# A change to a kernel

A Trainium2 kernel in raw Bass. Each change is traced through the code before it is run; then its result is given, and at the end why.

## The inputs

From the reference program:

~~~python
D_MODEL = 1024
BATCH = 1
SEQ = 512
DEPTH = 2
N_EVEN = (DEPTH + 1) // 2
N_ODD = DEPTH // 2
ALPHA = (2 * DEPTH) ** 0.25
BETA = (8 * DEPTH) ** -0.25
LN_EPS = 1e-5
MLSTM_HEADS = 4
RET_HEADS = 4
HEAD_DIM = D_MODEL // 8
MLSTM_W = MLSTM_HEADS * HEAD_DIM
RET_W = RET_HEADS * HEAD_DIM
CHUNK = 128
CONV_WIDTH = 4
IN0_SPLITS = (MLSTM_W, 2 * MLSTM_W, 3 * MLSTM_W, 4 * MLSTM_W,
              4 * MLSTM_W + MLSTM_HEADS, 4 * MLSTM_W + 2 * MLSTM_HEADS,
              4 * MLSTM_W + 2 * MLSTM_HEADS + RET_W,
              4 * MLSTM_W + 2 * MLSTM_HEADS + 2 * RET_W,
              4 * MLSTM_W + 2 * MLSTM_HEADS + 3 * RET_W)
IN0_COLS = 4 * MLSTM_W + 2 * MLSTM_HEADS + 4 * RET_W
DIL_HEADS = 8
DIL_DH = D_MODEL // 16
DIL_W = DIL_HEADS * DIL_DH
DIL_CONFIGS = ((128, 1), (512, 4), (2048, 16))
IN1_COLS = len(DIL_CONFIGS) * 3 * DIL_W
N_EXPERTS = 32
N_GROUPS = 4
EXPERTS_PER_GROUP = N_EXPERTS // N_GROUPS
TOP_K = 2
D_EXPERT = D_MODEL // 4
MOE_BLOCK = 128
def setup_inputs(seed: int = 0) -> dict:
    key = jax.random.key(seed)
    ks = jax.random.split(key, 18)
    f32 = jnp.float32
    def nrm(k, shape, scale):
        return jax.random.normal(k, shape, f32) * scale
    return {
        "x": nrm(ks[0], (BATCH, SEQ, D_MODEL), 1.0),
        "w_in_even": nrm(ks[1], (N_EVEN, D_MODEL, IN0_COLS), D_MODEL ** -0.5),
        "i_bias": nrm(ks[2], (N_EVEN, MLSTM_HEADS), 0.1),
        "f_bias": jnp.linspace(3.0, 6.0, MLSTM_HEADS)[None] + nrm(ks[3], (N_EVEN, MLSTM_HEADS), 0.1),
        "conv_w": nrm(ks[4], (N_EVEN, CONV_WIDTH, 2 * MLSTM_W), CONV_WIDTH ** -0.5),
        "conv_b": nrm(ks[5], (N_EVEN, 2 * MLSTM_W), 0.02),
        "mlstm_norm_g": 1.0 + nrm(ks[6], (N_EVEN, MLSTM_W), 0.02),
        "ret_norm_g": 1.0 + nrm(ks[7], (N_EVEN, RET_W), 0.02),
        "w_out_even": nrm(ks[8], (N_EVEN, MLSTM_W + RET_W, D_MODEL), (MLSTM_W + RET_W) ** -0.5 * BETA),
        "w_in_odd": nrm(ks[9], (N_ODD, D_MODEL, IN1_COLS), D_MODEL ** -0.5),
        "w_out_odd": nrm(ks[10], (N_ODD, DIL_W, D_MODEL), DIL_W ** -0.5 * BETA),
        "router_w": nrm(ks[11], (D_MODEL, N_EXPERTS), D_MODEL ** -0.5),
        "router_bias": nrm(ks[12], (N_EXPERTS,), 0.01),
        "w_gate": nrm(ks[13], (DEPTH, N_EXPERTS, D_MODEL, D_EXPERT), D_MODEL ** -0.5),
        "w_up": nrm(ks[14], (DEPTH, N_EXPERTS, D_MODEL, D_EXPERT), D_MODEL ** -0.5),
        "w_down": nrm(ks[15], (DEPTH, N_EXPERTS, D_EXPERT, D_MODEL), D_EXPERT ** -0.5 * BETA),
        "ln_g": 1.0 + nrm(ks[16], (DEPTH, 2, D_MODEL), 0.02),
        "ln_b": nrm(ks[17], (DEPTH, 2, D_MODEL), 0.02),
    }
def setup_inputs(seed=0):
    import zlib
    import numpy as np
    out = dict(_drawn_inputs(seed))
    spreads = {}
    factors = {'i_bias': 200.0, 'conv_b': 3.12, 'ret_norm_g': 3.468}
    for name, (base, spread) in spreads.items():
        noise = np.random.default_rng([zlib.crc32(name.encode()), seed]).standard_normal(out[name].shape)
        drawn = base * np.exp(spread * noise) if base else spread * noise
        out[name] = __import__('jax').numpy.asarray(drawn.astype(out[name].dtype))
    for name, factor in factors.items():
        out[name] = (out[name] * factor).astype(out[name].dtype)
    return out
~~~

## The kernel

This version passes the check below. Parts that the changes do not touch are left out, as marked.

~~~python
import concourse.bass as bass
from concourse import mybir
from contextlib import ExitStack, contextmanager
class Count:
    def __init__(self, eng, name="count"):
        self.eng, self.reg = eng, eng.alloc_register(name)
    def wait(self, sem, value, met):
        self.eng.reg_mov(self.reg, value)
        value = self.eng.snap(self.reg)
        self.eng.wait_ge(met, 1)
        self.eng.wait_ge(sem, value)
class Order:
# ... lines 13 to 15 left out
    def __call__(self, ins, plain=False):
# ... lines 17 to 24 left out
    def rolled(self, i, per_iter, iters):
# ... lines 26 to 29 left out
        self.loop, self.n = None, start + per_iter * iters
def trunk(nc, x, w_in_even, i_bias, f_bias, conv_w, conv_b, mlstm_norm_g, ret_norm_g, w_out_even,
# ... lines 32 to 36 left out
    P = 128
    T, D = x.shape[1], x.shape[2]
    NT, KT = T // P, D // P
# ... lines 40 to 46 left out
    NFIX = 9
    TRIP = 6
    NCOL = NFIX + 3 * TRIP + 3
# ... lines 50 to 64 left out
    with ctx:
        KB = 1024
        BASE = 20 * KB
        class Zone:
            def __init__(self, start, size):
                self.at, self.end = start, start + size
            def take(self, name, shape, dt):
                n = 1
                for s in shape[1:]:
                    n *= s
                n *= 2 if dt == bf16 else 4
                t = nc.alloc_sbuf_tensor_at(name, shape, dt, offset=self.at)
                self.at += (n + 31) // 32 * 32
                assert self.at <= self.end, name
                return t
        spare = Zone(4 * KB, 12 * KB)
        lnab = spare.take("lnab", [P, 2, D], f32)
        xs = spare.take("xs", [P, D], f32)
        router_z = Zone(12 * KB, 4 * KB)
# ... lines 84 to 86 left out
        low = Zone(BASE - 4 * KB, KB)
# ... lines 88 to 93 left out
        const = Zone(BASE, 18 * KB)
# ... lines 95 to 98 left out
        before = const.take("before", [P, P], bf16)
# ... lines 100 to 112 left out
        rwg1 = Zone(const.at + KB, KB).take("rwg1", [P, KT, E], f32)
        router_z = Zone(const.at, KB)
# ... lines 115 to 118 left out
        cwr = Zone(const.at, 4 * KB).take("cwr", [5, D], f32)
        lngb_z = Zone(const.at, 8 * KB)
# ... lines 121 to 123 left out
        lngb_z = Zone(const.at, 8 * KB)
        sc = [[lngb_z.take(f"sc{i}{b}", [P, T], f32) for b in range(2)] for i in range(2)]
        lngb_z = Zone(const.at, 8 * KB)
        dd1 = lngb_z.take("dd1", [P, 1280], f32)
        mbd = lngb_z.take("mbd", [P, NT, P], f32)
        wdx = Zone(const.at, 8 * KB).take("wdx", [P, 2, D], f32)
# ... lines 130 to 137 left out
        h = Zone(BASE + 18 * KB, 16 * KB).take("h", [P, NT, D], f32)
        wgx = Zone(BASE + 18 * KB, 16 * KB).take("wgx", [P, 2, KT, F], f32)
        z = Zone(BASE + 18 * KB, 16 * KB)
        pt = [z.take(f"pt{i}", [P, 1280], f32) for i in range(2)]
        dd = [z.take("dd0", [P, 1280], f32), dd1]
        XZ = BASE + 34 * KB
        z = Zone(XZ, 32 * KB)
        xt_hi = z.take("xt_hi", [P, KT, T], f32r)
        xt_lo = z.take("xt_lo", [P, KT, T], f32r)
        R = BASE + 66 * KB
        z = Zone(R, 48 * KB)
        raw = [z.take(f"raw{i}", [P, 4, C], f32) for i in range(2)]
        wh = [z.take(f"wh{i}", [P, 4, C], f32r) for i in range(2)]
        wl = [z.take(f"wl{i}", [P, 4, C], f32r) for i in range(2)]
        z = Zone(R + 48 * KB, 90 * KB)
        zy = Zone(z.at, 32 * KB)
        ymt_hi = zy.take("ymt_hi", [P, NH, T], f32r)
        ymt_lo = zy.take("ymt_lo", [P, NH, T], f32r)
        yrt_hi = zy.take("yrt_hi", [P, NH, T], f32r)
        yrt_lo = zy.take("yrt_lo", [P, NH, T], f32r)
        qk = z.take("qk", [P, 2, 2, NH, T], f32)
        v = z.take("v", [P, 2, NT, NH, VW], f32)
        pads = Zone(z.at, 8 * KB)
        wif_hl = pads.take("wif_hl", [P, KT, P], f32r)
        glo = pads.take("glo", [64, T], f32)
        og = z.take("og", [P, 2, NT, NH * HD], f32)
        mb = z.take("mb", [P, NH, T], f32)
        rows = z.take("rows", [64, T], f32)
        mrow = z.take("mrow", [4, T], f32)
        zf = z.take("zf", [4, T], f32)
        ex = z.take("ex", [4, T], f32)
        gn = z.take("gn", [P, 2, NH * HD], f32)
        hm = z.take("hm", [P, NT, HD], f32)
        mvr = z.take("mvr", [P, 4 * NT, 2], f32)
        z = Zone(R + 48 * KB, 90 * KB)
        yo_hi, yo_lo = (Zone(z.at + i * 8 * KB, 8 * KB).take(s, [P, NT, T], f32r)
# ... lines 174 to 186 stand in the diff
        place1 = tail_z.take("place1", [P, T], f32)
        twice = tail_z.take("twice", [P, T], f32)
        pz = Zone(z.at, 16 * KB)
        near_t = pz.take("near_t", [P, 448], f32)
        jdiff = pz.take("jdiff", [P, 224], i32)
        quarter = pz.take("quarter", [P, 224], i32)
        rest = pz.take("rest", [P, 224], f32)
        jfloat = pz.take("jfloat", [P, 224], f32)
        pts[0] = [z.take(f"pts0{b}", [P, NT * T], f32) for b in range(2)]
        v3 = z.take("v3", [P, 3, NT, 8 * DH], f32)
        near1 = z.take("near1", [P, 2, 224], f32)
        wgu, wd = [], []
        for i, at in enumerate((34, 82, 130)):
            z = Zone(BASE + at * KB, 48 * KB)
            wgu.append(z.take(f"wgu{i}", [P, 2, 2, KT, F], f32))
            wd.append(z.take(f"wd{i}", [P, 2, 2, D], f32))
        z = Zone(BASE + 130 * KB, 32 * KB)
        y2 = [z.take(f"y2{i}", [P, 2 * D], f32) for i in range(NT)]
        A = BASE + 178 * KB
        ht = Zone(A, 16 * KB).take("ht", [P, KT, T], f32)
        z = Zone(A, 16 * KB)
        xg = [z.take(f"xg{i}", [P, D], f32) for i in range(3)]
        xgt = z.take("xgt", [P, KT, P], f32)
        z = Zone(A + 16 * KB, 8 * KB)
        yt = [z.take(f"yt{i}", [P, D], f32) for i in range(2)]
        cmp = Zone(A + 16 * KB, 3 * KB).take("cmp", [1, NOVER, E], f32)
        z = Zone(A + 16 * KB, 8 * KB)
        sel = z.take("sel", [P, NT, E], f32)
        msel = z.take("msel", [P, NT, E], f32)
        m8g = z.take("m8g", [P, NT, 4, 8], f32)
        t1 = z.take("t1", [P, 2, NT, E], f32)
        pos = z.take("pos", [P, NT, E], f32)
# ... lines 219 to 232 left out
        z = Zone(A + 24 * KB, 2 * KB)
# ... lines 234 to 249 left out
        z = Zone(20480 - 3 * KB, 3 * KB)
# ... lines 251 to 253 left out
        z = Zone(20480 - 3 * KB, 3 * KB)
# ... lines 255 to 258 left out
        z = Zone(20480 - 3 * KB, 3 * KB)
# ... lines 260 to 262 left out
        bank = [ctx.enter_context(nc.psum_tensor(f"bank{i}", [P, 512], f32)) for i in range(8)]
# ... lines 264 to 279 left out
        READ, NEG_ABS, ROWS, UC = 1, 2, 3, 4
# ... lines 281 to 286 left out
        w_hi, w_lo = sem("w_hi_ready"), sem("w_lo_ready")
# ... lines 288 to 322 left out
        (xg_tr, xgt_a, xgt_d, gu_done, sg_ready, hh_ready, ht_tr, ht_sb, dn_done, ya_ready,
# ... lines 324 to 337 left out
        U_WOUT, U_ODD, U_WOUT2 = 16, 20, 38
# ... lines 339 to 342 left out
        def raw_of(u, slot):
            return early[slot] if u in (U_ODD, U_ODD + 1) else raw[slot]
# ... lines 345 to 356 left out
        def loads_of(u):
            c = (u - U_ODD) // 2
# ... lines 359 to 366 left out
        def _(sp):
# ... lines 368 to 373 left out
            def load_unit(u, slot, w, row0, col):
                sp.wait_ge(w_lo, u + 1)
                sp.dma_start(raw[slot][:, :, :], unit_src(w, row0, col)).then_inc(raw_in[slot], 16)
            def load_ln(n):
                if n == 1 or n == 3:
                    sp.wait_ge(dn_done[n // 2], 4)
# ... lines 380 to 407 left out
            def refill(l, s, experts, q, at=0):
                sp.wait_ge(gu_half[l], q - 2)
                load_gate_up(l, s, experts, at, (0,))
                sp.wait_ge(gu_done[l], q - 2)
                load_gate_up(l, s, experts, at, (1,))
            def load_pair(l, s, experts, q=None):
                if q is not None:
                    refill(l, s, experts, q)
                else:
                    load_gate_up(l, s, experts)
                if q is not None:
                    sp.wait_ge(dn_done[l], q - 2)
                load_down(l, s, experts)
            def odd_unit(m):
                (g, o), dst = ODD[m // 2], raw_of(U_ODD + m, m % 2)
                w = xo.rearrange("(p k) c -> p k c", k=KT)[:, 4 * (m % 2):4 * (m % 2) + 4, :]
                if o is None:
                    sp.dma_start(dst[:, :, :], w[:, :, 2 * C:3 * C]).then_inc(raw_in[m % 2], 16)
                    return
                src = w.rearrange("p k (g s o c) -> p k g s o c", g=3, s=3, o=2)
                for i in range(2):
                    part = src[:, :, i + 1, 2, o, :] if g is None else src[:, :, g, i, o, :]
                    sp.dma_start(dst[:, :, 256 * i:256 * (i + 1)], part).then_inc(raw_in[m % 2], 16)
            def expert_weights(l):
                refill(l, 0, (7,), 3, at=1)
                for q in range(4, NFIX):
                    refill(l, q % 3, (2 * q, 2 * q + 1), q)
                sp.wait_ge(blk_ready, l + 1)
                iters = sp.value_load(ni[0:1, 0:1], min_val=1, max_val=3)
                with sp.Fori(0, iters) as it:
                    for j in range(TRIP):
                        e = [sp.value_load(be[0:1, ds(2 * TRIP * it + (2 * j + b), 1)], min_val=0, max_val=E - 1)
                             for b in range(2)]
# ... lines 441 to 450 stand in the diff
                for t in range(NT):
                    sp.dma_start(y2[t][:, :], y_rows[l][2 * t * P:2 * (t + 1) * P, :]
                                 .rearrange("(p c) d -> p (c d)", c=2)).then_inc(y2_in[t], 16)
                load_ln(2 * l + 1)
            def zero_rows(n):
                l, at = n // 4, 2 * P * (n % 4)
                if n == 0:
                    sp.wait_ge(consts, 1)
                sp.dma_start(y_rows[l][at:at + 2 * P, :].rearrange("(p c) d -> p c d", c=2),
                             lnab[:, 0:1, :].to_broadcast([P, 2, D])).then_inc(y_zero, 16)
            for u in range(1, 2 * 8):
                load_unit(u, u % 2, xe, u % 2 * 4 * P, slice(CHUNK_COL[u // 2], CHUNK_COL[u // 2] + C))
                if 4 <= u < 12:
                    zero_rows(u - 4)
            sp.wait_ge(y_zero, 8 * 16)
            load_ln(0)
            for u in range(4):
                half, c = u // 2, u % 2
                if u == 3:
                    sp.wait_ge(o_ready, 8)
                    for t in range(NT):
                        sp.dma_start(h[:, t, :], x[0, t * P:(t + 1) * P, :]).then_inc(x_in[t], 16)
                load_unit(U_WOUT + u, c, woe, half * 4 * P, slice(c * C, (c + 1) * C))
            sp.wait_ge(unit_done, U_WOUT + 2)
            load_gate_up(0, 0, (0, 1))
            sp.wait_ge(xt_ps, KT + 2 * NH)
            load_gate_up(0, 2, (5,), at=1)
            load_down(0, 2, (4, 5))
            sp.wait_ge(unit_done, U_WOUT + 2 + 2)
            load_down(0, 1, (2, 3))
            sp.wait_ge(w_lo, U_ODD + 2)
            load_down(0, 0, (0, 1))
            sp.wait_ge(tile_out, NT)
            load_gate_up(0, 1, (2, 3), parts=(0,))
            sp.wait_ge(unit_done, U_ODD + 2)
            load_gate_up(0, 1, (2, 3), parts=(1,))
            sp.wait_ge(rows_out, 16 * NT)
            load_gate_up(0, 2, (4,))
            sp.wait_ge(xg_in[0][0], 16)
# ... lines 490 to 495 stand in the diff
                odd_unit(m)
                if m == 8:
                    load_ln(2)
            for c in range(2):
                load_unit(U_WOUT2 + c, c, woo, 0, slice(c * C, (c + 1) * C))
            sp.wait_ge(unit_done, U_WOUT2 + 2)
            load_gate_up(1, 0, (0, 1))
            sp.wait_ge(w_lo, U_WOUT2 + 2 + 2)
            load_down(1, 0, (0, 1))
            sp.wait_ge(yl, 4)
            load_pair(1, 2, (4, 5))
            sp.wait_ge(tile_out, 2 * NT)
            load_gate_up(1, 1, (2, 3), parts=(1,))
            sp.wait_ge(unit_done, U_WOUT2 + 2 + 2)
            load_gate_up(1, 1, (2, 3), parts=(0,))
            sp.wait_ge(rows_out, 2 * 16 * NT)
            load_down(1, 1, (2, 3))
            sp.wait_ge(xg_in[1][0], 16)
            load_extra(1)
            expert_weights(1)
            load_y(1)
            for t in range(NT):
                wait_ln(sp, t)
                sp.dma_start(out[0, t * P:(t + 1) * P, :], h[:, t, :]).then_inc(out_stored, 16)
            sp.wait_ge(out_stored, 16 * NT)
        @block.gpsimd
        def _(pool):
            link = Order(pool, pool_o)
            column_reg = pool.alloc_register("column")
            def column(value):
                pool.reg_mov(column_reg, value)
                return pool.snap(column_reg, min_val=0, max_val=NCOL - 1)
# ... lines 528 to 584 left out
            def dispatch(l):
# ... lines 586 to 604 left out
                for q in range(NFIX):
# ... lines 606 to 612 left out
                iters = pool.value_load(ni[0:1, 0:1], min_val=1, max_val=3)
                with pool.Fori(0, iters) as it, moved.rolled(it, 2 * TRIP, 0):
                    for j in range(TRIP):
                        q, s, par = TRIP * it + (NFIX + j), (NFIX + j) % 3, (NFIX + j) % 2
# ... lines 617 to 621 left out
                        link.count.wait(y_out[l][par], (TRIP // 2 * 16) * it + 16 * ((NFIX + j) // 2), consts)
# ... lines 623 to 626 left out
                for s in range(3):
                    link.count.wait(xg_in[l][s], (TRIP // 3 * 16) * iters + 16 * ((NFIX + 5 - s) // 3), consts)
                col = column(TRIP * iters + NFIX)
                pool.tensor_copy(last_to[:, :], td[:, ds(col, 1)]).then_inc(last_in, 1)
                link.count.wait(dn_done[l], TRIP * iters + NFIX, consts)
                pool.iota(twice[:, :], pattern=[[2, T]], base=0, channel_multiplier=0, **exact).then_inc(last_in, 1)
                for par in range(2):
                    link.count.wait(y_out[l][par], (TRIP // 2 * 16) * iters + 16 * ((NFIX + 1 - par) // 2), consts)
# ... lines 635 to 643 left out
        def _(act):
# ... lines 645 to 649 left out
            def split_unit(u, slot):
                act.wait_ge(raw_in[slot], 16 * loads_of(u))
                act.wait_ge(unit_done, u + 1)
                act.activation(wh[slot][:, :, :], raw_of(u, slot)[:, :, :], ACT.Copy).then_inc(w_hi, 1)
# ... lines 654 to 785 left out
            def experts(l):
# ... lines 787 to 796 left out
                def pair(q, par, first):
                    act.wait_ge(gu_done[l], q + 1)
                    if not first:
                        act.wait_ge(hh_ready[l], q)
                    act.activation(sg[:, :], bank[2][:, 0:F], ACT.Silu).then_inc(sg_ready[l], 1)
                    act.wait_ge(ht_tr[l], q + 1)
                    if not first:
                        act.wait_ge(dn_done[l], q)
                    act.activation(htt[:, :, :], bank[4][:, 0:2 * P].rearrange("p (k t) -> p k t", t=P),
                                   ACT.Copy).then_inc(ht_sb[l], 1)
                    keep_rows(q + 1)
                    act.wait_ge(dn_done[l], q + 1)
                def keep_y(par):
                    act.activation(yt[par][:, 0:512], bank[5][:, :], ACT.Copy).then_inc(ya_ready[l], 1)
                act.wait_ge(blk_ready, l + 1)
                keep_rows(0)
                for q in range(NFIX):
                    pair(q, q % 2, q == 0)
                    if q + 3 < NFIX:
                        s = q % 3
                        for b in range(2 if q else 1):
                            act.dma_start(wd[s][:, b, :, :].rearrange("p k n -> p (k n)"),
                                          w_down[l][2 * (q + 3) + b:2 * (q + 3) + b + 1]
                                          .rearrange("a (p k) n -> p (a k n)", p=P)).then_inc(wd_in[l][s], 16)
                    if q >= 2:
                        act.wait_ge(y_out[l][q % 2], 16 * (q // 2))
                    keep_y(q % 2)
                iters = act.value_load(ni[0:1, 0:1], min_val=1, max_val=3)
                with act.Fori(0, iters) as it:
                    for j in range(TRIP):
                        par = (NFIX + j) % 2
                        pair(TRIP * it + (NFIX + j), par, False)
                        act.wait_ge(y_out[l][par], (TRIP // 2 * 16) * it + 16 * ((NFIX + j) // 2))
                        keep_y(par)
                def first_rows(t):
# ... lines 832 to 840 stand in the diff
                act.wait_ge(ht_tr[l], last + 1)
                act.wait_ge(dn_done[l], last)
# ... lines 843 to 854 stand in the diff
                    act.activation(h[:, t, C:D], bank[4 + t][:, :], ACT.Identity, scale=rstd[:, t:t + 1],
                                   bias=nmr[:, 8 + t:9 + t]).then_inc(n_act, 1)
                for k in range(KT):
                    act.wait_ge(xt_tr, KT // 2 * half + k // 2 + 1)
                    act.activation(xt_t[:, k, 256 * half:256 * (half + 1)], turned(half, k), ACT.Identity,
                                   scale=lnx[:, 0, k:k + 1], bias=lnx[:, 1, k:k + 1]).then_inc(xt_a, 1)
# ... lines 861 to 869 stand in the diff
                else:
                    act.wait_ge(unit_done, U_ODD + 2 * c + 4)
                g, o = ODD[c]
                if o is None:
                    ins = act.activation(v3[:, 0, i, :], bank[i][:, :], ACT.Copy)
                elif g is None:
                    ins = act.activation(v3[:, 1:3, i, 256 * o:256 * (o + 1)],
                                         bank[i][:, :].rearrange("p (g c) -> p g c", g=2), ACT.Copy)
                elif g == 0:
                    ins = act.activation(kg0[:, 2 * o + i - 2, :], bank[i][:, :], ACT.Copy)
                else:
                    ins = act.activation(k12[:, 2 * o + i - 2, g - 1, :].rearrange("p (a j) -> p a j", a=4),
                                         perm(bank[i][:, :]), ACT.Copy)
                ins.then_inc(kept[i], 1)
            def exps(n):
                hp, t = divmod(n, NT)
                act.wait_ge(nm_ready, n + 1)
                for b in range(2):
                    s = sc[n % 2][b][:, (0 if t else P):T]
                    ins = act.activation(s, s, ACT.Exp, scale=SLOPES[2 * hp + b], bias=nm[:, n, b:b + 1],
                                         accum_out=dn[:, n, b:b + 1])
                ins.then_inc(p_ready, 1)
            def keep_weights(n):
                hp, t = divmod(n, NT)
                act.wait_ge(t_ready, n + 1)
                if t == 0 and hp in (1, 2):
                    act.wait_ge(o2_ready, hp)
                lo = 0 if t else P
                act.activation(pts[hp // 3][0][:, T * t + lo:T * (t + 1)], bank[4 + 2 * (n % 2)][:, lo:T], ACT.Copy)\
                   .then_inc(pta, 1)
            def heads_hi(hp):
                act.wait_ge(o2_ready, hp + 1)
                act.activation(in_row_order(yo_hi[:, hp, :]), in_step_order(bank[3 if hp == 2 else 6][:, :]), ACT.Copy).then_inc(yh, 1)
            for m in range(16):
                if m:
                    split_unit(U_ODD + m + 1, (m + 1) % 2)
# ... lines 906 to 915 left out
            split_unit(U_ODD + 17, 1)
# ... lines 917 to 941 left out
        def _(dve):
            link = Order(dve, dve_o)
            dve.sem_inc(w_lo, 2)
# ... lines 945 to 949 left out
            def split_unit(u, slot):
                dve.wait_ge(w_hi, u + 1)
                dve.tensor_tensor(wl[slot][:, :, :], raw_of(u, slot)[:, :, :], wh[slot][:, :, :], ALU.subtract)\
                   .then_inc(w_lo, 1)
# ... lines 954 to 975 left out
            dve.tensor_tensor(wl[0][:, 2:4, :], raw[0][:, 2:4, :], wh[0][:, 2:4, :], ALU.subtract).then_inc(w_lo, 1)
# ... lines 977 to 1229 left out
            def route(l):
# ... lines 1231 to 1307 left out
                dve.tensor_copy(be[0:1, 0:2 * TRIP + 2], row128[0:1, 2 * NFIX:E])
# ... lines 1309 to 1311 left out
            def experts(l):
# ... lines 1313 to 1320 left out
                def pair(q, first):
# ... lines 1322 to 1326 left out
                    dve.wait_ge(dn_done[l], q + 1)
# ... lines 1328 to 1334 left out
                       .then_inc(xs_ready[l], 1)
                def gate_diagonal(n):
                    if n >= 2:
                        dve.wait_ge(ga_ps, 2 * NT * l + n - 1)
                    dve.tensor_scalar(rw[:, 4 * (n % 2):4 * (n % 2) + 4, :].rearrange("p k e -> p (k e)"), ident[:, :],
                                      ga[:, n // NT, n % NT:n % NT + 1], None, ALU.mult).then_inc(ga_diag, 1)
                def last_places():
                    dve.wait_ge(last_in, 2 * (l + 1))
                    dve.wait_ge(ga_ps, 2 * NT * (l + 1))
                    link(dve.tensor_copy(last_tof[:, 0:1], last_to[:, :]))
                    link(dve.tensor_scalar(last_tof[:, 1:2], last_tof[:, 0:1], 1.0, None, ALU.subtract))
                    dve.scalar_tensor_tensor(place[:, :], twice[:, :], last_tof[:, 0:1], bank[3][:, :], ALU.is_equal, ALU.mult)
                    link(dve.scalar_tensor_tensor(place1[:, :], twice[:, :], last_tof[:, 1:2], bank[7][:, :],
                                                  ALU.is_equal, ALU.mult))
                    dve.tensor_tensor(place[:, :], place[:, :], place1[:, :], ALU.add).then_inc(place_ready, 1)
                dve.wait_ge(ln_in, 32 * (2 * l + 1))
                keep_rows(0)
                residual_rows(0, 0)
                for q in range(NFIX):
                    pair(q, q == 0)
                    if q >= 2:
                        dve.wait_ge(y_out[l][q % 2], 16 * (q // 2))
                    keep_y(q % 2)
                    residual_rows(q + 1, (q + 1) % 3)
                    if q < 2 * NT:
                        gate_diagonal(q)
                iters = dve.value_load(ni[0:1, 0:1], min_val=1, max_val=3)
                with dve.Fori(0, iters) as it:
                    for j in range(TRIP):
                        par = (NFIX + j) % 2
                        pair(TRIP * it + (NFIX + j), False)
                        dve.wait_ge(y_out[l][par], (TRIP // 2 * 16) * it + 16 * ((NFIX + j) // 2))
                        keep_y(par)
# ... lines 1368 to 1386 stand in the diff
                   .then_inc(y2_both, 1)
            def add_last(t, l):
                hs = h[:, t, 0:C]
                dve.wait_ge(y2_both, NT * l + t + 1)
                dve.wait_ge(halves_ps, 2 * (NT * l + t) + 1)
                link(dve.tensor_tensor(hs, hs, bank[t][:, :], ALU.add))
                tile_stats(t, 0)
                dve.wait_ge(halves_ps, 2 * (NT * l + t) + 2)
                return dve.bn_stats(stat[:, 2 * t + 1, :], bank[4 + t][:, :])
            def scales_and_left(half):
                at = 2 * half
                for t in (at, at + 1):
                    ins = dve.bn_aggr(mv[:, t, :], stat[:, 2 * t:2 * t + 2, :])
                link(ins)
                rsqrt(mv[:, at:at + 2, 1], 2, at)
                dve.scalar_tensor_tensor(nmr[:, 8 + at:10 + at], mv[:, at:at + 2, 0], -1.0, rstd[:, at:at + 2],
                                         ALU.mult, ALU.mult).then_inc(ls_ready, 1)
                dve.wait_ge(ls_ready, half + 1)
                for t in (at, at + 1):
                    dve.tensor_scalar(h[:, t, 0:C], h[:, t, 0:C], rstd[:, t:t + 1], nmr[:, 8 + t:9 + t],
                                      ALU.mult, ALU.add).then_inc(n_dve, 1)
            def split_turned(half, ks):
                cols = slice(256 * half, 256 * (half + 1))
                for k in ks:
                    dve.wait_ge(xt_a, KT * half + k + 2)
                    link(dve.tensor_copy(xt_hi[:, k:k + 2, cols], xt_t[:, k:k + 2, cols]))
# ... lines 1413 to 1427 stand in the diff
                dve.wait_ge(ln_in, 2 * 32)
                for t in range(NT):
                    link(dve.tensor_tensor(h[:, t, :], h[:, t, :], lngb[:, 0, :], ALU.mult))
                    link(dve.tensor_tensor(h[:, t, :], h[:, t, :], lngb[:, 1, :], ALU.add))
            for t in range(NT):
                dve.wait_ge(x_in[t], 32)
            out_norm(0)
            route(0)
            experts(0)
            turn_and_split()
            def q_scales():
                for i in range(8):
                    ins = dve.memset(qsc[64 * (i % 2):64 * (i % 2) + 64, i // 2:i // 2 + 1], DH ** -0.5 / SLOPES[i])
                for a in range(4):
                    for i in range(2):
                        ins = dve.memset(acol[32 * a:32 * (a + 1), i:i + 1], float((127 + i) * a))
                link(ins)
            def distances():
                dve.wait_ge(near_ready, 1)
                far_ = near_t[:, :].rearrange("p (g c) -> p g c", g=2)
                link(dve.tensor_scalar(near0[:, :], near0[:, :], acol[:, 0:1], None, ALU.add))
                link(dve.tensor_scalar(near_t[:, 0:256], near0[:, :], 0.0, -BIG, ALU.is_gt, ALU.mult))
                link(dve.scalar_tensor_tensor(near0[:, P:256], near0[:, P:256], 0.0, near_t[:, P:256], ALU.add, ALU.add))
                link(dve.tensor_scalar(near_t[:, 0:P], near0[:, 0:P], -float(P), -BIG, ALU.is_lt, ALU.mult))
                link(dve.tensor_tensor(near0[:, 0:P], near0[:, 0:P], near_t[:, 0:P], ALU.add))
                link(dve.tensor_scalar(near1[:, :, :], near1[:, :, :], acol[:, 1:2], None, ALU.add))
                link(dve.tensor_scalar(far_, near1[:, :, :], 0.0, -BIG, ALU.is_gt, ALU.mult))
                link(dve.tensor_tensor(near1[:, :, :], near1[:, :, :], far_, ALU.add))
                link(dve.tensor_scalar(quarter[:, :], jdiff[:, :], 2, None, ALU.arith_shift_right))
                link(dve.tensor_copy(rest[:, :], quarter[:, :]))
                link(dve.tensor_copy(jfloat[:, :], jdiff[:, :]))
                link(dve.scalar_tensor_tensor(rest[:, :], rest[:, :], -4.0, jfloat[:, :], ALU.mult, ALU.add))
                link(dve.scalar_tensor_tensor(near1[:, 1, :], rest[:, :], -BIG, near1[:, 1, :], ALU.mult, ALU.add))
# ... lines 1461 to 1512 left out
            for m in range(16):
                if m:
                    split_unit(U_ODD + m + 1, (m + 1) % 2)
# ... lines 1516 to 1532 left out
                    keep_weights(m - 6)
            split_unit(U_ODD + 17, 1)
            biased(8)
            divide(8)
            biased(9)
            keep_weights(8)
            divide(9)
            biased(10)
            keep_weights(9)
            divide(10)
            biased(11)
            keep_weights(10)
            divide(11)
            split_unit(U_WOUT2, 0)
            biased(12)
            keep_weights(11)
            divide(12)
            keep_odd(8, 0)
            biased(13)
            keep_weights(12)
            divide(13)
            keep_odd(8, 1)
            biased(14)
            keep_weights(13)
            divide(14)
            biased(15)
            keep_weights(14)
            divide(15)
            heads_lo(2)
            split_unit(U_WOUT2 + 1, 1)
            keep_weights(15)
            heads_lo(3)
            out_norm(1)
# ... lines 1566 to 1574 stand in the diff
        def _(pe):
            pe.sem_inc(unit_done, 2)
            def keep_warm(n, b=7):
                for _ in range(n):
                    pe.matmul(bank[b][:, :], ident[:, :], dist[:, :], start=True, stop=True)
            def in_order(xp, k, i):
                return xp[:, k, i * P:(i + 1) * P]
            def by_residue(xp, k, i):
                return perm(xp[:, k, :])[:, i, :]
            pe.wait_ge(early_consts, IDENT)
            for t in range(NT):
                pe.wait_ge(x_in[t], 16)
                for k in range(KT):
                    ins = pe.transpose(bank[k][:, t * P:(t + 1) * P], h[:, t, k * P:(k + 1) * P], ident[:, :])
                    if t == NT - 1:
                        ins.then_inc(xt_ps, 1)
            def taps():
                pe.wait_ge(cw_in, 32)
                pe.wait_ge(xt_l, KT)
                for k in range(8):
                    ins = pe.transpose(bank[6][:, 5 * k:5 * k + 5], cwr[0:5, k * P:(k + 1) * P], ident[0:5, 0:5])
                ins.then_inc(small_ps, 1)
            def gates():
                pe.wait_ge(gate_lo, 1)
                for k in range(KT):
                    if k:
                        pe.matmul(bank[7][0:64, :], wif_hl[:, k, 0:64], xt_lo[:, k, :], start=False, stop=False)
                    ins = pe.matmul(bank[7][:, :], wif_hl[:, k, :], xt_hi[:, k, :], start=(k == 0), stop=(k == KT - 1))
                    if k == 0:
                        pe.matmul(bank[7][0:64, :], wif_hl[:, k, 0:64], xt_lo[:, k, :], start=False, stop=False)
                ins.then_inc(small_ps, 1)
            def u_cols():
                pe.wait_ge(gate_dve, ROWS)
# ... lines 1608 to 1614 left out
            def even_part(u, tiles):
                c, half, slot = u // 2, u % 2, u % 2
                if tiles[0] == 0:
                    if u:
                        pe.wait_ge(w_lo, u + 3)
                    else:
                        pe.wait_ge(first_lo, 1)
                for i in tiles:
                    if half == 0 and c:
                        pe.wait_ge(kept[i], c)
                    for kk in range(4):
                        k = 4 * half + kk
                        if u == 0 and i == 0 and kk == 2:
                            pe.wait_ge(w_lo, 3)
# ... lines 1629 to 1640 left out
            def out_part(c, tiles):
                if tiles[0] == 0:
                    pe.wait_ge(w_lo, U_WOUT + c + 3)
# ... lines 1644 to 1693 left out
            def out_and_logits(l, hi, lo, u, first):
                def tile(t, c):
                    out_tile(hi, lo, t, c, first)
                pe.wait_ge(w_lo, u + 3)
                tile(0, 0)
                tile(1, 0)
                pe.wait_ge(w_lo, u + 4)
# ... lines 1701 to 1807 left out
            def experts(l):
# ... lines 1809 to 1859 left out
                def down(q, s, extra=False):
# ... lines 1861 to 1867 left out
                    ins.then_inc(dn_done[l], 1)
# ... lines 1869 to 1873 left out
                def add_last_rows():
                    pe.wait_ge(place_ready, l + 1)
                    pe.wait_ge(ya_ready[l], TRIP * iters + (NFIX + 1))
                    pe.wait_ge(yd_ready[l], TRIP * iters + (NFIX + 1))
                    for t in range(NT):
                        to = place[:, t * P:(t + 1) * P]
                        pe.matmul(bank[t][:, :], to, yt[NFIX % 2][:, 0:C], start=True, stop=True).then_inc(halves_ps, 1)
                        pe.matmul(bank[4 + t][:, :], to, yt[NFIX % 2][:, C:D], start=True, stop=False)
# ... lines 1882 to 1887 left out
                for q in range(NFIX):
# ... lines 1889 to 1903 left out
                iters = pe.value_load(ni[0:1, 0:1], min_val=1, max_val=3)
                with pe.Fori(0, iters) as it:
                    for j in range(TRIP):
                        q, q0 = TRIP * it + (NFIX + j), NFIX + j
                        s, n = q0 % 3, (q0 + 1) % 3
                        gate_up(q, s, (TRIP // 3 * 64) * it + 64 * (q0 // 3 + 1) - (0 if s else 32), False)
                        pe.wait_ge(xg_in[l][n], (TRIP // 3 * 16) * it + 16 * ((q0 + 1) // 3 + 1))
                        turn(q + 1, n)
                        hidden_t(q, False)
                        residual(q, False)
                        pe.wait_ge(wd_in[l][s], (TRIP // 3 * 32) * it + 32 * (q0 // 3 + 1) - (0 if s else 16))
                        down(q, s)
                last, s = TRIP * iters + NFIX, NFIX % 3
                gate_up(last, s, (TRIP // 3 * 64) * iters + 64 * (NFIX // 3 + 1) - 32, False)
                hidden_t(last, False)
                residual(last, False)
                pe.wait_ge(wd_in[l][s], (TRIP // 3 * 32) * iters + 32 * (NFIX // 3 + 1) - 16)
                down(last, s)
                add_last_rows()
            router(0)
            experts(0)
            def turn_half(half):
                pe.wait_ge(n_act, 2 * half + 2)
                pe.wait_ge(n_dve, 2 * half + 2)
                if half:
                    pe.wait_ge(xt_a, 4)
                for k in range(KT):
                    for j in range(2):
                        ins = pe.transpose(turned(half, k)[:, j * P:(j + 1) * P], h[:, 2 * half + j, k:D:KT], ident[:, :])
                    if k % 2:
                        ins.then_inc(xt_tr, 1)
            def first_part(v, half):
                if half == 0:
# ... lines 1937 to 1946 stand in the diff
                        for n, (xp, wp) in enumerate(((xt_hi, wh), (xt_hi, wl), (xt_lo, wh))):
                            ins = pe.matmul(bank[i][:, cols], wp[v][:, kk, i * P:(i + 1) * P], xp[:, k, cols],
                                            start=(k == 0 and n == 0), stop=(k == 7 and n == 2))
                    if half and v and i < 3:
                        ins.then_inc(bank_done, 1)
                if half:
                    ins.then_inc(unit_done, 1)
            turn_half(0)
            first_part(0, 0)
            turn_half(1)
            first_part(1, 0)
            first_part(0, 1)
            first_part(1, 1)
            def odd_part(v, tiles):
                c, half, slot = v // 2, v % 2, v % 2
                g, o = ODD[c]
                if tiles[0] == 0:
                    pe.wait_ge(w_lo, U_ODD + v + 3)
                for i in tiles:
                    if half == 0:
                        pe.wait_ge(kept[i], 8 + c)
                    for kk in range(4):
                        k = 4 * half + kk
                        for n, (xp, wp) in enumerate(((xt_hi, wh), (xt_hi, wl), (xt_lo, wh))):
                            if o is None:
                                a, b = in_order(xp, k, i), wp[slot][:, kk, :]
                            elif g is None:
                                a, b = by_residue(xp, k, i), wp[slot][:, kk, :]
                            else:
                                a, b = wp[slot][:, kk, i * P:(i + 1) * P], xp[:, k, :]
                            ins = pe.matmul(bank[i][:, :], a, b, start=(k == 0 and n == 0), stop=(k == 7 and n == 2))
                    if half and i < 3:
                        ins.then_inc(bank_done, 1)
# ... lines 1980 to 2084 left out
            pe.wait_ge(w_lo, U_WOUT2 + 3)
# ... lines 2086 to 2092 left out
            pe.wait_ge(w_lo, U_WOUT2 + 4)
# ... lines 2094 to 2129 left out
~~~

## The check

Each version is built for the chip and then run in the instruction-level simulator with its race detector on. The run must end, and the outputs must be finite and agree with the reference within bounds. A version can fail by a data race, a semaphore race, a deadlock, NaN or inf, wrong values, a read of memory that it has not written, or a refusal by the build. The simulator fills memory that was never written with NaN and refuses most reads of bytes that still belong to an earlier tile.

## Change 1, to the kernel above

~~~diff
--- before.py
+++ after.py
@@ -174,13 +174,13 @@
                         for i, s in enumerate(("yo_hi", "yo_lo")))
         early_z = Zone(z.at, 16 * KB)
         early = [early_z.take(f"early{i}", [P, 4, C], f32) for i in range(2)]
-        xt_t = Zone(z.at, 16 * KB).take("xt_t", [P, KT, T], f32)
         qg0 = z.take("qg0", [P, NT, T], f32)
         kg0 = z.take("kg0", [P, NT, T], f32)
         pts = [[], []]
         pts[1].append(Zone(z.at, 8 * KB).take("pts10", [P, NT * T], f32))
         q12 = z.take("q12", [P, NT, 2, T], f32)
         pts[1].append(Zone(z.at, 8 * KB).take("pts11", [P, NT * T], f32))
+        xt_t = Zone(z.at, 16 * KB).take("xt_t", [P, KT, T], f32)
         k12 = z.take("k12", [P, NT, 2, T], f32)
         tail_z = Zone(z.at, 6 * KB)
         place = tail_z.take("place", [P, T], f32)
@@ -441,10 +441,6 @@
                         load_pair(l, (NFIX + j) % 3, e, TRIP * it + (NFIX + j))
                 e = [sp.value_load(be[0:1, ds(2 * TRIP * iters + b, 1)], min_val=0, max_val=E - 1) for b in range(2)]
                 load_pair(l, NFIX % 3, e, TRIP * iters + NFIX)
-                if l == 0:
-                    sp.wait_ge(dn_done[0], TRIP * iters + (NFIX - 1))
-                    for m in range(2):
-                        odd_unit(m)
                 return iters
             def load_y(l):
                 sp.wait_ge(moe_done, l + 1)
@@ -490,6 +486,8 @@
             load_extra(0)
             iters = expert_weights(0)
             load_y(0)
+            for m in range(2):
+                odd_unit(m)
             sp.wait_ge(dn_done[0], TRIP * iters + (NFIX + 1))
             for m in range(2, 18):
                 sp.wait_ge(w_lo, U_ODD + m + 1)
@@ -832,9 +830,6 @@
                     act.wait_ge(y2_in[t], 16 * (l + 1))
                     act.activation(h[:, t, :], y2[t][:, 0:D], ACT.Identity, scale=ga[:, 0, t:t + 1]).then_inc(y2_first, 1)
                 last = TRIP * iters + NFIX
-                if l == 0:
-                    for u in range(2):
-                        split_unit(U_ODD + u, u)
                 act.wait_ge(gu_done[l], last + 1)
                 act.wait_ge(hh_ready[l], last)
                 act.activation(sg[:, :], bank[2][:, 0:F], ACT.Silu).then_inc(sg_ready[l], 1)
@@ -843,12 +838,13 @@
                 act.activation(htt[:, :, :], bank[4][:, 0:2 * P].rearrange("p (k t) -> p k t", t=P),
                                ACT.Copy).then_inc(ht_sb[l], 1)
                 first_rows(0)
-                first_rows(1)
                 act.wait_ge(dn_done[l], last + 1)
                 act.wait_ge(y_out[l][NFIX % 2], (TRIP // 2 * 16) * iters + 16 * (NFIX // 2))
                 keep_y(NFIX % 2)
-                first_rows(2)
-                first_rows(3)
+                for t in range(1, NT):
+                    first_rows(t)
+                if l == 0:
+                    split_unit(U_ODD, 0)
             def turned_half(half):
                 act.wait_ge(ls_ready, half + 1)
                 for t in (2 * half, 2 * half + 1):
@@ -861,9 +857,9 @@
             router(0)
             experts(0)
             act.wait_ge(late_in, ALL_LATE)
-            act.wait_ge(w_lo, U_ODD + 4)
-            for half in range(2):
-                turned_half(half)
+            turned_half(0)
+            split_unit(U_ODD + 1, 1)
+            turned_half(1)
             def keep_odd(c, i):
                 if i < 3:
                     act.wait_ge(bank_done, 3 * (8 + c) + i + 1)
@@ -1368,19 +1364,12 @@
                         residual_rows(TRIP * it + (NFIX + j + 1), (NFIX + j + 1) % 3)
                 last = TRIP * iters + NFIX
                 last_places()
-                if l == 0:
-                    split_unit(U_ODD, 0)
                 dve.wait_ge(sg_ready[l], last + 1)
                 dve.wait_ge(ht_tr[l], last)
                 dve.tensor_tensor(hh[:, :], sg[:, :], bank[2][:, F:2 * F], ALU.mult).then_inc(hh_ready[l], 1)
-                if l == 0:
-                    split_unit(U_ODD + 1, 1)
-                add_second(0, l)
-                add_second(1, l)
                 dve.wait_ge(dn_done[l], last + 1)
                 dve.wait_ge(y_out[l][NFIX % 2], (TRIP // 2 * 16) * iters + 16 * (NFIX // 2))
                 keep_y(NFIX % 2)
-                add_second(2, l)
             def add_second(t, l):
                 dve.wait_ge(y2_first, NT * l + t + 1)
                 dve.scalar_tensor_tensor(h[:, t, :], y2[t][:, D:2 * D], ga[:, 1, t:t + 1], h[:, t, :], ALU.mult, ALU.add)\
@@ -1413,15 +1402,20 @@
                     dve.tensor_tensor(xt_lo[:, k:k + 2, cols], xt_t[:, k:k + 2, cols], xt_hi[:, k:k + 2, cols],
                                       ALU.subtract).then_inc(xt_l, 1)
             def turn_and_split():
-                add_last(0, 0)
+                for t in range(2):
+                    add_second(t, 0)
+                    ins = add_last(t, 0)
+                add_second(2, 0)
                 add_second(3, 0)
-                link(add_last(1, 0))
+                link(ins)
                 scales_and_left(0)
+                split_unit(U_ODD, 0)
+                split_turned(0, (0, 2))
                 add_last(2, 0)
-                split_turned(0, (0, 2))
                 link(add_last(3, 0))
                 split_turned(0, (4, 6))
                 scales_and_left(1)
+                split_unit(U_ODD + 1, 1)
                 split_turned(1, (0, 2, 4, 6))
             def gain_and_bias():
                 dve.wait_ge(xt_tr, KT)
@@ -1566,9 +1560,8 @@
             route(1)
             experts(1)
             for t in range(NT):
+                add_second(t, 1)
                 ins = add_last(t, 1)
-                if t == 0:
-                    add_second(3, 1)
             link(ins)
             layer_norm()
         @block.tensor
@@ -1937,10 +1930,10 @@
                     pe.wait_ge(w_lo, U_ODD + v + 3)
                 pe.wait_ge(xt_l, 2 * KT + 4 * half + 2 * (v + 1))
                 cols = slice(256 * half, 256 * (half + 1))
-                for i in (2, 0, 1, 3) if v == 0 and half == 0 else range(4):
+                for i in range(4):
                     if v == 0 and half == 0 and i == 0:
                         pe.wait_ge(xt_a, KT)
-                    if v == 0 and half == 0 and i == 3:
+                    if v == 0 and half == 0 and i == 2:
                         pe.wait_ge(xt_l, 2 * KT + 3)
                     for kk in range(4):
                         k = 4 * v + kk
~~~

### Trace

1. Hunks in order.
 - Layout: `xt_t` moves from the offset of `early` to that of `k12`.
 - SP `expert_weights`: the wait on `dn_done[0]` and `odd_unit(0)`, `odd_unit(1)` are removed; the two units now follow `load_y(0)`.
 - ACT `experts`: two splits are removed before the last SiLU; `first_rows(1..3)` follow `keep_y`; `split_unit(U_ODD, 0)` ends layer 0.
 - ACT after `experts(0)`: the wait on `w_lo` at `U_ODD + 4` goes; `split_unit(U_ODD + 1, 1)` sits between the two `turned_half` calls.
 - DVE `experts`: splits and `add_second` calls are removed.
 - DVE `turn_and_split` and the layer-1 tail: those calls reappear in a new order.
 - PE `first_part`: order 0,1,2,3, with the `xt_l` wait moved from bank 3 to bank 2.

2. Addresses, in KB above BASE. The zone starts at 66+48=114. `yo_*` and `early` use sub-zones, so `z.at` stays 114. `qg0` is 114–122, `kg0` 122–130, `q12` 130–146, `k12` 146–162, `tail_z` 162–168. The new `xt_t` has 8·512·4 bytes = 16 KB, so it takes 146–162 and does not advance `z`. No later offset moves. `y2[2]` is 146–154 and `y2[3]` is 154–162; `wgu[2]` is 130–162. The new overlaps are therefore `y2[2]`, `y2[3]`, `wgu[2]`, `pts11` and `k12`, while the overlap with `early` disappears.

3. Can ACT write `xt_t` while `y2[2]` or `y2[3]` is still being read? ACT reads them itself in `first_rows(2)` and `first_rows(3)`, each with `.then_inc(y2_first, 1)`. DVE reads them in `add_second(2, 0)` and `add_second(3, 0)`, which wait for `y2_first` 3 and 4. Both stand before `scales_and_left(0)`, whose `.then_inc(ls_ready, 1)` ACT awaits as `act.wait_ge(ls_ready, half + 1)`. The Trainium skill's PSUM page states that the VectorE queue is strict FIFO, and between those reads and that increment DVE also stops on linked waits. ACT's own reads are covered by the same chain through `y2_first`. The old order had `add_second(3, 0)` after `add_last(0, 0)`; now it is ahead of `ls_ready`, as the new placement needs.

4. Who overwrites `xt_t` before its last read? `k12` is written by `keep_odd` for later column groups, after `bank_done`. Those matmuls follow `first_part(1, 1)`, which waits `xt_l` ≥ 16+4+4=24, all eight of `split_turned`. That `xt_l` increment is on the subtract, the last printed reader. `pts11` comes later still. `place` begins at 162 and `twice` at 166. This overlap is ordered.

5. Do the early loads now hit live weights? `early` is 114–130, which is `wd[1]`. With last = 6·iters+9 in slot 0, slot 2 belongs to last−1 and slot 1 to last−2. The removed wait, `dn_done[0]` ≥ 6·iters+8, covered last−2. Now the loads follow `sp.wait_ge(moe_done, l + 1)`. The increment of `moe_done` is left out, but the pool's tail waits `dn_done[l]` at `TRIP * iters + NFIX` and then both `y_out` counts. The gather into `y2` needs the stored rows of last−1, hence `dn_done` ≥ last, which is stronger than the removed wait.

6. `raw_in` counts: `odd_unit(0)` posts two DMAs on slot 0 and `odd_unit(1)` two on slot 1. For m=2 SP waits `w_lo` ≥ 23, which is the split of unit 20, itself behind `raw_in[0]` in full. No two units of one slot are in flight together. `raw[0]` (66–74, in `wd[0]`) is written only after `dn_done` ≥ last+1.

7. Can the early loads be held up by ACT or DVE? Before them come `moe_done`, four `y2` loads and `load_ln(1)`, whose printed wait is `dn_done[0]` ≥ 4. The pool waits on pairs through last−1 only. Nothing printed there depends on the moved splits.

8. Splits. ACT unit 20 waits `unit_done` ≥ 21 and unit 21 waits ≥ 22. The initial 2 plus units 0–19 gives 22, so both pass without any odd unit finishing. `wh` and `wl` (82–114) lie on `wgu[1]`, last used by pair last−2; ACT has passed `dn_done` ≥ last+1. DVE's `split_unit(20)` waits `w_hi` ≥ 21 and raises `w_lo` to 23; unit 21 raises it to 24. The main loops restart at unit 22 from m=1, so none is split twice or missed.

9. Cycle check, layer 0. PE ends `down(last)`; ACT does `keep_y`, then `first_rows(1..3)`. DVE does `keep_y`, `add_second(0)`, then `add_last(0, 0)` with `halves_ps` ≥ 1, then 2. PE issues tile t's `bank[t]` matmul first; lines 1882 to 1887, which supply the second increment, are left out. `add_last` waits 2t+1 and 2t+2, which fits a per-tile wait on `y2_both` of t+1. After tile 1, DVE makes `add_second(2)` and `(3)`, so PE can finish tiles 2 and 3.

10. Next: `ls_ready`=1; `turn_half(0)` needs `n_act` 2 and `n_dve` 2. ACT fills `xt_a` to 8 before its second split. DVE splits unit 20 and pairs 0 and 2, so `xt_l`=18 and `first_part(0, 0)` starts. At i=2 it waits `xt_l` ≥ 19, reached after `add_last(2)`, `add_last(3)` and k=4; their matmuls are already issued. `scales_and_left(1)` gives `ls_ready`=2; ACT by then has only its unit 21 split, needing `raw_in[1]`. `turn_half(1)` precedes `first_part(1, 0)`, which needs `w_lo` 24, raised by DVE before `split_turned(1, ...)`. No wait points backwards. The `late_in` wait keeps its place; its issuer is left out.

11. PSUM: DVE now reads `bank[2]` and `bank[3]` after pairs 0 and 2, so does PE overwrite them early? `first_part` writes bank 2 only after `xt_l` ≥ 19, behind both `add_last` calls in DVE order; bank 3 follows. Banks 0 and 1 wait `xt_a` ≥ 8. With the old 2-first order this would have collided; the order was changed with it. The bank map `turned` is left out and unaltered.

12. `link(ins)` in `turn_and_split` attaches to `add_last(1, 0)`'s `bn_stats` after two unlinked instructions. No other linked instruction lies between, so the count keeps issue order. The `bn_aggr` reads of `stat` stand behind it, tile 0's statistics being earlier in the FIFO.

13. Layer 1: `add_second(t, 1)` then `add_last(t, 1)` for each t. `y2_both` reaches 4+t+1 immediately before it is awaited. `first_rows(t)` on ACT waits only `y2_in` and follows `keep_y`. Final `link(ins)` covers tile 3. No new operand kind or name appears; `add_second` is defined before both callers run.

14. Weighing: no fault found in printed lines. The riskiest new access is the write of `xt_t` over `y2[2]` and `y2[3]`, closed by `act.wait_ge(ls_ready, half + 1)` behind all four `add_second` calls. The removed `w_lo` wait guarded only the old overlap with `early`. The remaining risk lies in unseen lines, chiefly the issuer of `late_in` and PE lines 1882 to 1887. The forecast is a pass.

Verdict before the run: it passes the check (chance of passing: 86 in 100).

### Result

The version passed the check. It also gave the right result on a Trainium2 chip.

## Why change 1 passed

A near version failed with a data race:

~~~text
PsumBankConflict: PSUM bank conflict (core 0): PE WRITE(bank2) and the earlier DVE READ(bank2) both use PSUM bank 2, partitions 0-31, and nothing orders them: the earlier instruction is DVE instruction #659 and engine PE is only synchronized with DVE instructions through #658.
Prior Instruction I-4955 : DVE TensorTensor wait:S[last_rows_halves_in_psum]>=5 out=[dt.float32@h_101_set+2048:[[4096, 128], [1, 512]]] in=[dt.float32@h_101_set+2048:[[4096, 128], [1, 512]], dt.float32@bank2_set:[[512, 128], [1, 512]]] op=AluOpType.add  update:S[dve_order]++1
[cut]
~~~

From that version to this one:

~~~diff
--- before.py
+++ after.py
@@ -1931,8 +1931,8 @@
                 pe.wait_ge(xt_l, 2 * KT + 4 * half + 2 * (v + 1))
                 cols = slice(256 * half, 256 * (half + 1))
-                for i in (2, 0, 1, 3) if v == 0 and half == 0 else range(4):
+                for i in range(4):
                     if v == 0 and half == 0 and i == 0:
                         pe.wait_ge(xt_a, KT)
-                    if v == 0 and half == 0 and i == 3:
+                    if v == 0 and half == 0 and i == 2:
                         pe.wait_ge(xt_l, 2 * KT + 3)
                     for kk in range(4):
~~~

The easiest place to break was PE's first odd-layer matmul into `bank[2]`, in `first_part(0, 0)`. In this version DVE runs `split_turned(0, (0, 2))` before `add_last(2, 0)`. The two subtracts bring `xt_l` to 18, which is all that the opening wait asks for (2·8 + 0 + 2). At that point `add_last(2, 0)` may still have to read `bank[2]`.

The near version keeps the order `(2, 0, 1, 3)` and waits for 19 only at `i == 3`, so bank 2 is written on `xt_l` 18 alone. Its message shows this: the DVE read waits for `last_rows_halves_in_psum` >= 5, which is 2·2 + 1, and uses offset 2048, row tile 2 of `h`. That is `link(dve.tensor_tensor(hs, hs, bank[t][:, :], ALU.add))` with t = 2. It is #659, while PE is ordered only through #658, likely the subtract that made 18.

The changed lines put bank 2 third, behind `pe.wait_ge(xt_l, 2 * KT + 3)`. The 19th count comes from k = 4, after `add_last(2, 0)` and `add_last(3, 0)`, so banks 2 and 3 are both free. In the kernel before the change, the 2-first order was safe because `add_last(2, 0)` preceded `split_turned(0, (0, 2))`. The rule, from the message and the Trainium skill's PSUM page, is that two engines on one bank and quadrant must be ordered.

The trace in hindsight. Step 11 decided it: it asked whether PE writes banks 2 and 3 too early, closed it with `xt_l` ≥ 19 behind both `add_last` calls, and foresaw that "the old 2-first order this would have collided", which the near version's message confirms. Step 14 named the `xt_t` overlap as the riskiest access instead; that overlap is ordered, as step 3 shows.

Step 13 is false in one detail: it has `first_rows(t)` on ACT follow `keep_y`, but `first_rows(0)` still stands before `act.wait_ge(dn_done[l], last + 1)` and `keep_y`, and only tiles 1 to 3 follow, as steps 1 and 9 say; nothing in the verdict turns on it. Step 2's list of new overlaps leaves out the even layer's `v`, which starts at 146. Step 3's contrast is empty, since `add_second(3, 0)` stood ahead of `scales_and_left(0)` before the change too. The recount agrees: 18, 19 and 24 for `xt_l`, 23 and 24 for `w_lo`, 146–162 for `xt_t`.

Step 5 rested on the unseen increment of `moe_done`, step 6 on the unseen `ODD` table for two DMAs per unit, step 9 on the left-out rest of `add_last_rows`, step 11 on the unseen `turned`. The pass settles that none of these, nor the `late_in` doubt, fails this check.

To carry over. When a change moves a PSUM read behind the operations whose count another engine waits for, recount which reads each wait value now covers, bank by bank, and check that the first write of each bank stands behind a value reached after its last read.
